# A change to a kernel

A Trainium2 kernel in raw Bass. Each change is traced through the code before it is run; then its result is given, and at the end why.

## The inputs

From the reference program:

~~~python
D_MODEL = 1024
BATCH = 1
SEQ = 512
DEPTH = 1
HGRN_EXPAND = 128
HGRN_WIDTH = D_MODEL
HGRN_HEADS = HGRN_WIDTH // HGRN_EXPAND
HGRN_HEAD_V = HGRN_WIDTH // HGRN_HEADS
HGRN_CHUNK = 16
POOL_WINDOWS = (2, 4, 8, 16)
POOL_GROUPS = len(POOL_WINDOWS)
POOL_WIDTH = D_MODEL
POOL_GROUP_DIM = POOL_WIDTH // POOL_GROUPS
D_FF = 4 * D_MODEL
IN_COLS = 4 * HGRN_WIDTH + POOL_WIDTH + 2 * D_MODEL
DEEPNORM_ALPHA = (2.0 * DEPTH) ** 0.25
DEEPNORM_BETA = (8.0 * DEPTH) ** -0.25
LN_EPS = 1e-5
RMS_EPS = 1e-6
DEPTH_2 = 2
HEAD_DIM = 64
FOX_HEADS = 8
RET_HEADS = 8
FOX_WIDTH = FOX_HEADS * HEAD_DIM
RET_WIDTH = RET_HEADS * HEAD_DIM
EVEN_MIX_WIDTH = FOX_WIDTH + RET_WIDTH
FOX_Q_BLOCK = 128
RET_CHUNK = 128
EVEN_SIZES = (FOX_WIDTH, FOX_WIDTH, FOX_WIDTH, FOX_HEADS, RET_WIDTH, RET_WIDTH, RET_WIDTH, EVEN_MIX_WIDTH)
EVEN_IN = sum(EVEN_SIZES)
EVEN_SPLITS = tuple(int(v) for v in np.cumsum(EVEN_SIZES)[:-1])
NSA_HEADS = 16
NSA_KV_GROUPS = 4
N_BRANCH = 3
CMP_BLOCK = 32
def setup_inputs(seed=0):
    out = dict(first_inputs(seed))
    for name, value in second_inputs(seed + 1).items():
        if name != "x":
            out[name + "_2"] = value
    return out
def setup_inputs(seed=0):
    import zlib
    import numpy as np
    out = dict(_drawn_inputs(seed))
    spreads = {}
    factors = {'lb_logits': 5.079,
     'hgrn_norm_g': 6.294,
     'pool_scale': 3.667,
     'even_b_f_2': 41.875,
     'even_gn_g_2': 2.906,
     'odd_norm_g_2': 3.447,
     'odd_b_gate_2': 7.003,
     'odd_pe_k_2': 8.0,
     'odd_pe_v_2': 3.591}
    for name, (base, spread) in spreads.items():
        noise = np.random.default_rng([zlib.crc32(name.encode()), seed]).standard_normal(out[name].shape)
        drawn = base * np.exp(spread * noise) if base else spread * noise
        out[name] = __import__('jax').numpy.asarray(drawn.astype(out[name].dtype))
    for name, factor in factors.items():
        out[name] = (out[name] * factor).astype(out[name].dtype)
    return out
~~~

## The kernel

This version passes the check below. Parts that the changes do not touch are left out, as marked.

~~~python
from contextlib import ExitStack
import numpy as np
import concourse.bass as bass
from concourse import mybir
F32 = mybir.dt.float32
U32 = mybir.dt.uint32
F16 = mybir.dt.float16
BF16 = mybir.dt.bfloat16
ALU = mybir.AluOpType
ACT = mybir.ActivationFunctionType
AX_X = mybir.AxisListType.X
RMAX = bass.bass_isa.ReduceOp.max
P = 128
SEQ = 512
DM = 1024
TT = SEQ // P
KC = DM // P
SLOTW = 256
NSLOT = 3
NHIGH = 3
EXPONENT = 0x7F800000
TOP = 2.0 ** 14
LEAST = 2.0 ** -100
HEADS_H = 8
CH = 16
D_FF = 4 * DM
HD = 64
NH = 16
NG = 4
NC = 31
CMP_HIDDEN = 256
LN_EPS = 1e-5
# ... lines 33 to 38 stand in the diff
    return ((u + 0x7FFF + ((u >> 16) & 1)) >> 16).astype(np.uint16)
def bf16_value(bits):
    return (bits.astype(np.uint32) << 16).view(np.float32)
def packed(bits):
    return np.ascontiguousarray(bits.reshape(P, -1)).view(np.uint32)
def constants():
    p = np.arange(P)
    c = {}
    c["ident"] = np.eye(P, dtype=np.float32)
    c["ones"] = np.ones((P, P), np.float32)
    c["half_mean"] = np.kron(np.eye(2), np.full((HD, HD), 1.0 / HD)).astype(np.float32)
    s, t = p[:, None], p[None, :]
    lv = [(s // CH == t // CH) & (s <= t)]
    for h in (16, 32):
        lv.append((s // (2 * h) == t // (2 * h)) & (s % (2 * h) < h) & (t % (2 * h) >= h))
    c["levels"] = np.stack(lv, 1).astype(np.uint32).reshape(P, 3 * P)
    c["tril_st"] = (s <= t).astype(np.float32)
    c["future"] = ((p[None, :] > p[:, None]) * BIG).astype(np.float32)
    pick = np.zeros((P, 8, P), np.float32)
    slope_row = np.zeros((P, SEQ), np.float32)
    for h in range(NH):
        rest = (-np.float64(slopes()[h]) * np.arange(SEQ)).astype(np.float32)
        for part in range(3):
            at = HD * (h % 2) + 3 * (h // 2) + part
            pick[at, h // 2, :] = 1.0
            slope_row[at] = bf16_value(bf16_bits(rest))
            rest = rest - slope_row[at]
    c["pick"] = packed(bf16_bits(pick))
# ... lines 67 to 78 left out
    c["eps"] = np.tile(np.array([LN_EPS, RMS_EPS, GN_EPS, 1.0, LN_EPS / ALPHA ** 2], np.float32), (P, 1))
# ... lines 80 to 93 left out
def build(nc, a, out):
# ... lines 95 to 97 left out
    with ctx:
# ... lines 99 to 105 left out
        slab = [sb(f"slab{i}", [P, 8, SEQ]) for i in range(6)]
        side = sb("side", [P, 18, SEQ])
        res = side[:, 0:8, :].rearrange("p (t h) n -> p t (h n)", t=TT)
        scr = sb("scr", [P, 6, SEQ])
# ... lines 110 to 121 left out
        gng = sb("gng", [P, 4])
# ... lines 123 to 125 left out
        eps = sb("eps", [P, 5])
# ... lines 127 to 134 left out
        bank = ctx.enter_context(nc.psum_tensor("bank", [P, 8, SEQ], F32))
        ps = [bank[:, i, :] for i in range(8)]
        SA, SB = ps[0:4], ps[4:8]
# ... lines 138 to 250 left out
        dve_chain = sem("dve_chain")
        S = {}
# ... lines 253 to 272 left out
        def s_(name):
            if name in counted:
                return counted[name][0]
            if name not in S:
                S[name] = sem(name)
            return S[name]
# ... lines 279 to 282 left out
            def own(s):
                counts[s] = counts.get(s, 0) + 1
                return counts[s]
            return own
        const_loads = [
# ... lines 288 to 293 left out
            (eps[:, :], cd["eps"]),
# ... lines 295 to 298 left out
            (gng[:, :], a["even_gn_g_2"][0].rearrange("(k p) -> p k", p=P)),
# ... lines 300 to 306 left out
        gain = {
            "ln1": (scr[:, 2:4, :], a["ln1_g"]), "ln1_b": (scr[:, 4:6, :], a["ln1_b"]),
            "ln2": (scr[:, 2:4, :], a["ln2_g"]), "ln2_b": (scr[:, 4:6, :], a["ln2_b"]),
            "rms_e": (slab[1][:, 0:2, :], a["even_norm_g_2"]), "rms_o": (slab[0][:, 0:2, :], a["odd_norm_g_2"]),
            "rms_f": (bytok(slab[4])[:, 2:4, 512:DM], a["final_g_2"].rearrange("(o n) -> o n", o=1)),
        }
        pooledT, mixT, kT, qT, vslab, gateT = slab
        xhalves = halves(xT[:, :, :])
        ghalves = halves(gateT[:, :, :])
        ohalves = {"o1": halves(slab[0][:, :, :]), "oe": halves(slab[2][:, :, :]), "oo": halves(slab[1][:, :, :])}
# ... lines 317 to 321 left out
        def hidden(b):
            x = slab[2 * (b % 2)][:, :, :]
            high = slab[4][:, 4 * (b % 2):4 * (b % 2) + 4, :].rearrange("p k n -> p (k n)").bitcast(F16)
            return x, (high.rearrange("p (k n) -> p k n", k=8), halves(x)[0])
        vtok = bytok(vslab)
        prob = slab[0]
        normed = bytok(slab[5])
# ... lines 329 to 334 left out
        a2 = [slab[2][:, 0:4, :], slab[2][:, 4:8, :]]
        kdup = [slab[3][:, 0:4, :], slab[3][:, 4:8, :]]
# ... lines 337 to 342 left out
        blocks = [slab[1][:, 4 * i:4 * i + 4, :].rearrange("p a n -> p (a n)")[:, 0:16 * NG * NC] for i in (0, 1)]
# ... lines 344 to 355 left out
        def pcmp(h):
            r = h // 8 * 32
            return slab[2][r:r + NC, h % 8, :]
# ... lines 359 to 363 left out
        class Att:
# ... lines 365 to 367 left out
            def q(self, h, t):
                r = h % 2 * HD
                return slab[0][r:r + HD, h // 2, t * P:(t + 1) * P]
            def k(self, h, b, n):
                r = h % 2 * HD
                if self.name == "fox":
                    return slab[0][r:r + HD, 4 + h // 2, 0:n]
# ... lines 375 to 378 left out
            def bias(self, m, e, n):
# ... lines 380 to 383 left out
            def y(self, m):
                return slab[5][:, m, :]
# ... lines 386 to 392 left out
        TPB = ps[4:6]
        OB = ps[6:8]
        def scores(i, e):
            return bank[:, 2 * (i % SCORE_SLOTS) + e, :]
        def probs(i, e, w):
            slot = 2 * (i % PROB_SLOTS) + e
            return scr[:, slot, 0:w] if slot < 6 else side[:, (10, 17)[e], 0:w]
# ... lines 400 to 409 left out
        def ret_buffer(m):
            rows = slab[0][:, 3:8, :] if m % 2 else xT[:, 0:5, :]
# ... lines 412 to 419 left out
        own_place = {
            slot_at("qf", 0): (by_rows(slab[1][:, 2:6, :]), f16_rows(slab[1][:, 6:8, :])),
            slot_at("qf", 1): (by_rows(slab[3][:, 0:4, :]), f16_rows(slab[3][:, 4:6, :])),
# ... lines 423 to 485 left out
        def _(pool):
# ... lines 487 to 489 left out
            for n in range(NSPLIT):
# ... lines 491 to 520 left out
                if n == split_index("vf", 0):
                    pool.wait_ge(s_("qf_mm"), n_("qf_mm", 4))
                    pool.dma_start(slab[3][:, :, :], cd["decay"].rearrange("p (l n) -> p l n", l=8)).then_inc(s_("decay_in"), 16)
# ... lines 524 to 542 left out
        def _(pe):
# ... lines 544 to 722 left out
            def hgrn_ss(h):
# ... lines 724 to 726 left out
                pe.matmul(SB[1][:, :], ones[:, :], scr[:, 3 + h % 2, :], start=True, stop=True).then_inc(s_("hg_ss"), 1)
            def attention(A):
                n, steps, N = A.name, A.steps, len(A.steps)
                for i in range(N + VALUE_LAG):
                    if i < N:
# ... lines 732 to 734 left out
                        for t, c in parts:
                            w = (t + 1) * P
                            for e in range(2):
                                rows, row = A.bias(m, e, w)
# ... lines 739 to 769 left out
                                    mm = pe.matmul(ob[e][:, t * P:(t + 1) * P], A.v(2 * m + e, b, j), turned_probs(s, e)[:, c + j * P:c + (j + 1) * P],
                                                   start=n == "fox" and first and j == 0, stop=True,
                                                   skip_group_check=True)
                        mm.then_inc(s_(n + "_pv"), 1)
            def retention():
                def pair_scores(m):
                    for group, js in enumerate(RET_GROUPS):
                        if m >= 1:
                            pe.wait_ge(s_("rt_ea"), 3 * (m - 1) + group + 1)
                        for j in js:
                            for e in range(2):
                                r = slice(e * HD, e * HD + HD)
                                mm = pe.matmul(ret_scores(e, j), slab[1][r, 4 + m, j * P:(j + 1) * P], slab[1][r, m, j * P:],
                                               start=True, stop=True)
                        mm.then_inc(s_("rt_sc"), 1)
                def values(m):
                    pe.wait_ge(s_("rt_ed"), 3 * m + 3)
                    if m == 0:
                        pe.wait_ge(s_("vr_centred"), 2)
                    if m >= 1:
                        pe.wait_ge(s_("rt_sq"), m)
                        pe.wait_ge(s_("rt_oc"), m)
                    for j in range(TT):
                        for e in range(2):
                            h = 2 * m + e
                            mm = pe.matmul(ps[6][e * HD:e * HD + HD, j * P:], vtok[:, j, 512 + h * HD:512 + (h + 1) * HD],
                                           ret_weights(m, e, j), start=j == 0, stop=j == TT - 1)
                    mm.then_inc(s_("rt_pv"), 1)
# ... lines 798 to 804 stand in the diff
                        pair_scores(m)
                    if m >= 2:
                        variances(m - 2)
                    if m >= 1:
                        values(m - 1)
                variances(3)
            def first_layer(x, i):
                w = slot(("ck", "cv")[x] + str(i))
                if i == 0:
                    pe.wait_ge(s_("blocks"), 2 * x + 2)
                for k in range(KC):
                    c = KC * i + k
                    mm = pe.matmul(hidden_of(x), blocks[x][:, c * NG * NC:(c + 1) * NG * NC], w[:, k, :],
                                   start=c == 0, stop=c == 15)
                mm.then_inc(s_(f"c{'kv'[x]}{i}_mm"), 1)
            def turn_hidden(x):
                pe.wait_ge(s_("hid_tok"), x + 1)
                for m in range(2):
                    mm = pe.transpose(hidden_turned(x)[:, m * NG * NC:(m + 1) * NG * NC], htok[x][:, m * P:(m + 1) * P],
                                      ident[0:NG * NC, 0:NG * NC])
                mm.then_inc(s_("cmp_t"), 1)
            def second_layer(x):
                if x == 0:
                    pe.wait_ge(s_("nsa_in"), NSA_IN)
                pe.wait_ge(s_("hid_there"), x + 1)
                if x == 0:
                    for o in range(2):
                        for m in range(2):
# ... lines 833 to 871 left out
            for t in range(TT):
                pe.wait_ge(x_in[t], 16)
                turn_tile("tr0", res, ps, t)
# ... lines 875 to 922 left out
            feat("wa", 8, ghalves, ps, late=(s_("gated"), 8), nlate=2, between=lambda: hgrn_ss(HEADS_H - 1),
# ... lines 924 to 1002 left out
        def _(act):
# ... lines 1004 to 1008 left out
            def root(name, kind, t):
# ... lines 1010 to 1012 left out
                act.activation(stat[:, t, c:c + 1], stat[:, t, c:c + 1], ACT.Sqrt, bias=eps[:, e:e + 1],
                               scale=sc).then_inc(s_(name + "_r"), 1)
            def squares(name, t, x):
                act.wait_ge(s_(x), t + 1)
                act.activation(scr[:, 0:2, :].rearrange("p a n -> p (a n)"), res[:, t, :], ACT.Square,
                               accum_out=stat[:, t, 17:18]).then_inc(s_(name + "_v"), 1)
            def norms(ln, rms, banks, key, x=None):
                lag = 2 if ln and rms else 1
                for t in range(TT):
# ... lines 1022 to 1027 left out
                    if ln:
                        root(ln, "ln", t)
                    if rms:
                        squares(rms, t, x or ln + "_y")
                        root(rms, "rms", t)
# ... lines 1033 to 1040 left out
            def turned(name, banks, t):
                c = INPUTS.index(name)
                act.wait_ge(s_("x_scale"), c + 1)
                for h in range(2):
                    n = 2 * t + h
                    act.wait_ge(s_(name + "_mm"), n_(name + "_mm", n + 1))
                    act.activation(xhalves[0][:, 4 * h:4 * h + 4, t * P:(t + 1) * P],
                                   banks[n % len(banks)][:, :].rearrange("p (j n) -> p j n", j=4), ACT.Copy,
                                   scale=xsc[:, c:c + 1]).then_inc(s_("x_high"), 1)
            split_before = set()
            def high(i):
                if i < len(stream) and stream[i][0] in SPLIT and i not in split_before:
# ... lines 1053 to 1057 left out
                    act.activation(high_of(i)[:, :, 0:m], loaded(i)[:, :, 0:m], ACT.Copy,
                                   scale=wsc[:, n:n + 1]).then_inc(s_("w_high"), 1)
# ... lines 1060 to 1073 left out
            def rstd(name, kind, t):
# ... lines 1075 to 1077 left out
                act.activation(v, v, ACT.Ln, bias=eps[:, e:e + 1], scale=sc).then_inc(act_chain, 1)
                act.wait_ge(act_chain, own(act_chain))
                act.activation(v, v, ACT.Exp, scale=-0.5).then_inc(s_(name + "_r"), 1)
# ... lines 1081 to 1083 left out
            for t in (2, 3):
                act.wait_ge(x_in[t], 16)
                act.activation(scr[:, 0:2, :].rearrange("p a n -> p (a n)"), res[:, t, :], ACT.Abs, accum_out=xmax[:, t:t + 1]).then_inc(act_chain, 1)
                act.wait_ge(act_chain, own(act_chain))
            act.wait_ge(s_("x_scale"), 1)
            for h in range(2):
                for t in range(TT):
                    act.wait_ge(s_("tr0_mm"), n_("tr0_mm", 2 * t + h + 1))
                    act.activation(xhalves[0][:, 4 * h:4 * h + 4, t * P:(t + 1) * P],
                                   ps[2 * t + h][:, :].rearrange("p (j n) -> p j n", j=4), ACT.Copy,
                                   scale=xsc[:, 0:1]).then_inc(s_("x_high"), 1)
            size_of(1)
            act.wait_ge(s_("pads"), 1)
            for m in range(8):
# ... lines 1098 to 1101 left out
                ev("pool", m, vpad[m % 2][:, CH:], bank=SA[m % 4][:, :], scale=undo("pool", m // 2))
# ... lines 1103 to 1105 left out
            for i in (1, 2):
                act.activation(lbt[:, i, :], lbt[:, i, :], ACT.Exp).then_inc(s_("lb_e"), 1)
                act.wait_ge(s_("lb_e"), own(s_("lb_e")))
            for m in range(8):
                if m % 2 == 0:
                    period("gb", m // 2)
                ev("gb", m, mixT[:, m, :], ACT.Sigmoid, bank=SB[m % 4][:, :], scale=undo("gb", m // 2))
                if m % 2 == 0:
                    following("gb", m // 2)
            for m in range(8):
                if m % 2 == 0:
                    period("f", m // 2)
                ev("f", m, kT[:, m, :], ACT.Sigmoid, bank=SA[m % 4][:, :], scale=undo("f", m // 2))
                if m % 2 == 0:
                    following("f", m // 2)
            period("wp")
            following("wp")
            for m in range(8):
                if m % 2 == 0:
                    period("q", m // 2)
                act.wait_ge(s_("q_mm"), n_("q_mm", m + 1))
                if m >= 2:
                    act.wait_ge(s_("q_ev"), n_("q_ev", m - 1))
                act.activation(scr[:, m % 2, :], SA[m % 4][:, :], ACT.Sigmoid, scale=undo("q", m // 2)).then_inc(s_("q_sg"), 1)
                act.wait_ge(s_("q_sg"), own(s_("q_sg")))
                if m % 2 == 0:
                    following("q", m // 2)
            for n in range(16):
                s, t = divmod(n, TT)
                if t == 0:
                    period("v", s)
                ev("v", n, vtok[:, t, s * SLOTW:(s + 1) * SLOTW], bank=SB[n % 4][:, 0:SLOTW], scale=undo("v", s))
                if t == 1:
                    following("v", s)
# ... lines 1140 to 1145 stand in the diff
                    act.activation(scr[:, 0, :], kT[:, h, :], ACT.Ln, bias=lbt[:, 3, h:h + 1],
                                   scale=lbt[:, 4, h:h + 1]).then_inc(s_("hg_lf"), 1)
                if h >= 2:
                    act.wait_ge(s_("hg_ss"), h - 1)
                    if h >= 3:
                        act.wait_ge(s_("hg_o"), h - 2)
                    act.activation(scr[:, 5, :], SB[1][:, :], ACT.Ln, bias=eps[:, 1:2], scale=1.0 / P).then_inc(s_("hg_ln"), 1)
                if h < HEADS_H:
                    act.wait_ge(s_("hg_G"), h + 1)
                    act.activation(scr[:, 2, :], scr[:, 1, :], ACT.Exp).then_inc(s_("hg_e"), 1)
                    act.activation(scr[:, 0, :], scr[:, 1, :], ACT.Exp, scale=-1.0).then_inc(s_("hg_e"), 1)
                if h >= 2:
                    act.wait_ge(s_("hg_ln"), h - 1)
                    act.activation(scr[:, 5, :], scr[:, 5, :], ACT.Exp, scale=-0.5).then_inc(s_("hg_rs"), 1)
            def hgrn_copies(h):
                p0 = 4 * (h % 2)
                r = 6 * h + 3
                act.wait_ge(s_("hg_lvl"), r + 1)
                act.wait_ge(s_("hg_evd"), 3 * h + 3)
                if h >= 2:
                    act.wait_ge(s_("hg_pv"), h - 1)
                act.activation(diag(prob[0:64, p0:p0 + 4, :].rearrange("p j n -> p (j n)"), 64, 64), SA[r % 4][0:64, :].rearrange("p (j n) -> p j n", j=4)[:, :, 64:P],
                               ACT.Copy).then_inc(s_("hg_eva"), 1)
                act.wait_ge(s_("hg_eva"), own(s_("hg_eva")))
                act.wait_ge(s_("hg_lvl"), r + 2)
                bank = SA[(r + 1) % 4]
                act.activation(prob[:, p0, P:4 * P], bank[:, 0:3 * P], ACT.Copy)
# ... lines 1173 to 1177 left out
            def hgrn_square(h):
# ... lines 1179 to 1181 left out
                act.activation(scr[:, 3 + h % 2, :], SB[0][:, :], ACT.Square).then_inc(s_("hg_sq"), 1)
                act.wait_ge(s_("hg_sq"), own(s_("hg_sq")))
            first_og = first_slot("og")
            for h in range(HEADS_H + 2):
# ... lines 1186 to 1195 left out
                if 1 <= h <= HEADS_H:
                    ev("ga", h - 1, kT[:, h - 1, :], ACT.Sigmoid, bank=SB[3][:, :], scale=undo("ga", (h - 1) // 2))
                if h < HEADS_H:
                    ev("og", h, gateT[:, h, :], ACT.Sigmoid, bank=SB[2][:, :], scale=undo("og", h // 2))
                    high(first_og + h + 1)
                if h >= 2:
                    act.wait_ge(s_("gate_x"), h - 1)
                    act.activation(ghalves[0][:, h - 2, :], qT[:, h - 2, :], ACT.Copy, scale=xsc[:, 1:2]).then_inc(s_("gate_high"), 1)
                if 1 <= h < HEADS_H:
                    hgrn_square(h - 1)
            size_of(slot_at("wa", 2))
            high(slot_at("wa", 2))
            def out_high(name, m, x, made, count):
                if m == 0:
                    act.wait_ge(s_("out_scale"), OUTS.index(name) + 1)
                act.wait_ge(s_(made), n_(made, count))
                act.activation(ohalves[name][0][:, m, :], x, ACT.Copy, scale=xsc[:, out_column(name)]).then_inc(s_("out_high"), 1)
            def out_slots(name):
                for i in range(3):
                    period(name, i)
                    if i < 2:
                        following(name, i)
            for i in range(4):
                if i == 3:
                    for m in (4, 5):
                        out_high("o1", m, mixT[:, m, :], "wa_ev", m + 1)
                period("wa", i)
                if i == 3:
                    out_high("o1", 6, mixT[:, 6, :], "wa_ev", 7)
                following("wa", i)
                if i == 2:
                    for m in range(4):
# ... lines 1228 to 1233 stand in the diff
            def hidden_high(b, q):
                act.wait_ge(s_("hid_scale"), b + 1)
                if b >= 2:
                    act.wait_ge(s_(f"dn{b - 2}_mm"), n_(f"dn{b - 2}_mm", 16))
                x, (high_half, _) = hidden(b)
                rows = slice(2 * q, 2 * q + 2)
                act.activation(high_half[:, rows, :], x[:, rows, :], ACT.Copy, scale=xsc[:, HIDDEN + b:HIDDEN + b + 1]).then_inc(s_("hid_high"), 1)
            for i, (kind, b) in enumerate(MLP):
                split_behind = {1: 0, 2: 1, 4: 2, 6: 3}.get(i)
                if kind == "up":
                    for m in range(8):
                        if m % 2 == 0:
                            period(f"up{b}", m // 2)
                        if m >= 2:
                            act.wait_ge(s_(f"hid{b}"), m - 1)
                        elif b > 0:
                            act.wait_ge(s_(f"hid{b - 1}"), 7 + m)
                        ev(f"up{b}", m, scr[:, m % 2, :], ACT.Relu, bank=(SA, SB)[i % 2][m % 4][:, :], scale=undo(f"up{b}", m // 2))
                        if m % 2 == 0:
                            following(f"up{b}", m // 2)
                        if m < 4 and split_behind is not None:
                            hidden_high(split_behind, m)
                elif b < 3:
                    for m in range(4):
                        period(f"dn{b}", m)
                        if m in (1, 2) and split_behind is not None:
                            hidden_high(split_behind, 2 * m - 2)
                            hidden_high(split_behind, 2 * m - 1)
                        if b == 2 and m == 3:
                            size_of(slot_at("qf", 1))
                            size_of(slot_at("fl", 0))
                        following(f"dn{b}", m)
                        if b == 2 and m == 1:
                            size_of(slot_at("qf", 0))
                        if b == 2 and m == 2:
                            high(slot_at("qf", 0))
            high(slot_at("qf", 1))
            high(slot_at("fl", 0))
            for i in range(3):
                period("dn3", i)
                if i < 2:
                    following("dn3", i)
            norms("ln2", "rms_e", SA, "qf")
            for m in range(4):
                ev("qf", m, slab[0][:, m, :], bank=SB[m][:, :], scale=undo_q("qf", m // 2))
                if m == 1:
                    size_of(slot_at("kf", 1))
            for m in range(4):
                if m % 2 == 0:
                    period("kf", m // 2)
                ev("kf", m, slab[0][:, 4 + m, :], bank=SA[m][:, :], scale=undo("kf", m // 2))
                if m % 2 == 0:
                    following("kf", m // 2)
            for n in range(8):
                s, t = divmod(n, TT)
                if t == 0:
                    period("vf", s)
# ... lines 1291 to 1296 stand in the diff
            act.wait_ge(s_("fl_ev"), own(s_("fl_ev")))
            act.wait_ge(s_("fl_ev"), n_("fl_ev", 1))
            period("qr", 0)
            following("qr", 0)
            act.activation(frow[1], frow[0], ACT.Abs).then_inc(act_chain, 1)
            act.wait_ge(act_chain, own(act_chain))
            act.activation(frow[1], frow[1], ACT.Exp, scale=-1.0).then_inc(act_chain, 1)
            act.wait_ge(act_chain, own(act_chain))
            act.activation(frow[1], frow[1], ACT.Ln, bias=eps[0:8, 3:4]).then_inc(s_("fl_ln"), 1)
            act.wait_ge(s_("fl_ln"), own(s_("fl_ln")))
            period("qr", 1)
            following("qr", 1)
            for i in range(2):
                period("kr", i)
                following("kr", i)
            for n in range(8):
                s, t = divmod(n, TT)
                if t == 0:
                    period("vr", s)
                ev("vr", n, vtok[:, t, 512 + s * SLOTW:512 + (s + 1) * SLOTW], bank=SB[n % 4][:, 0:SLOTW], scale=undo("vr", s))
                if t == 3:
                    following("vr", s)
            act.wait_ge(s_("frow"), 1)
            act.activation(side[HD:HD + 8, 15, :], side[0:8, 15, :], ACT.Copy).then_inc(s_("frow_both"), 1)
            for m in range(8):
                if m % 2 == 0:
                    period("ze", m // 2)
                act.wait_ge(s_("ze_mm"), n_("ze_mm", m + 1))
                if m >= 2:
                    act.wait_ge(s_("ze_ev"), n_("ze_ev", m - 1))
                act.activation(scr[:, m % 2, :], SA[m % 4][:, :], ACT.Sigmoid, scale=undo("ze", m // 2)).then_inc(s_("ze_sg"), 1)
                act.wait_ge(s_("ze_sg"), own(s_("ze_sg")))
                if m % 2 == 0:
                    following("ze", m // 2)
            def attention(A):
                n, steps, N = A.name, A.steps, len(A.steps)
                per, pairs = len(TILES) * A.branches, A.heads // 2
                name = {"fox": "oe", "nsa": "oo"}[n]
                highs = {VALUE_LAG + per * (m + 1) + 1: m for m in range(pairs)}
                for i in range(max(highs) + 1):
                    if i in highs:
                        out_high(name, highs[i], A.y(highs[i]), n + "_y", highs[i] + 1)
                    if TURN_LAG <= i < N + TURN_LAG:
                        s = i - TURN_LAG
                        w = width(steps[s][2])
                        if s >= TURNED_SLOTS:
                            act.wait_ge(s_(n + "_pv"), n_(n + "_pv", s - TURNED_SLOTS + 1))
                        for e in range(2):
                            act.wait_ge(s_(n + f"_tp{e}"), n_(n + f"_tp{e}", s + 1))
                            act.activation(turned_probs(s, e)[:, 0:w], TPB[e][:, 0:w], ACT.Copy).then_inc(s_(n + f"_te{e}"), 1)
                    if i < N:
                        parts = steps[i][2]
                        act.wait_ge(s_(n + "_dm"), n_(n + "_dm", i + 1))
                        for e in range(2):
                            if i >= PROB_SLOTS:
                                act.wait_ge(s_(n + f"_tp{e}"), n_(n + f"_tp{e}", i - PROB_SLOTS + 1))
                            for part, (t, c) in enumerate(parts):
                                cc = slice(c, c + (t + 1) * P)
# ... lines 1355 to 1360 stand in the diff
                for group, js in enumerate(RET_GROUPS):
                    act.wait_ge(s_("rt_sc"), 3 * m + group + 1)
                    if m >= 2:
                        act.wait_ge(s_("rt_pv"), m - 1)
                    w = sum(TT - j for j in js) * P
                    act.activation(ret_buffer(m)[:, :, RET_AT[js[0]]:RET_AT[js[0]] + w], bank[:, 2 * group:2 * group + 2, 0:w],
                                   ACT.Copy).then_inc(s_("rt_ea"), 1)
            def pair_square(m):
                act.wait_ge(s_("rt_pv"), m + 1)
                if m >= 1:
                    act.wait_ge(s_("rt_var"), m)
                act.activation(scr[:, 2, :], ps[6][:, :], ACT.Square).then_inc(s_("rt_sq"), 1)
                if m >= 2:
                    act.wait_ge(s_("yr"), m - 1)
                act.activation(scr[:, m % 2, :], ps[6][:, :], ACT.Copy).then_inc(s_("rt_oc"), 1)
            def pair_root(m):
# ... lines 1377 to 1383 stand in the diff
                if m == 4:
                    out_high("oe", 5, slab[5][:, 5, :], "yr", 2)
                if m >= 2:
                    pair_root(m - 2)
                if m >= 1:
                    pair_square(m - 1)
                if m == 3:
                    out_high("oe", 4, slab[5][:, 4, :], "yr", 1)
            pair_root(3)
# ... lines 1393 to 1398 stand in the diff
                rows = (SA, SB)[x][m][0:HD, :]
                act.activation(a2[x][0:HD, 2 * m, :], rows, ACT.Copy, scale=undo(name, 0)[0:HD, :])
                act.activation(a2[x][HD:P, 2 * m, 0:SEQ - 1], rows[:, 1:SEQ], ACT.Copy, scale=undo(name, 0)[0:HD, :]).then_inc(s_(name + "_ev"), 1)
                act.wait_ge(s_(name + "_ev"), own(s_(name + "_ev")))
            def keys_twice(x, name, m):
                act.wait_ge(s_(name + "_mm"), n_(name + "_mm", m + 1))
                rows = (SA, SB)[x][m][0:HD, :]
                act.activation(kdup[x][0:HD, 2 * m, :], rows, ACT.Copy, scale=undo(name, 0)[0:HD, :])
                act.activation(kdup[x][HD:P, 2 * m, :], rows, ACT.Copy, scale=undo(name, 0)[0:HD, :]).then_inc(s_(name + "_ev"), 1)
                act.wait_ge(s_(name + "_ev"), own(s_(name + "_ev")))
            def hidden_sigmoid(x):
                last = "c" + "kv"[x] + "1_mm"
                act.wait_ge(s_(last), n_(last, 1))
                act.activation(hsig[x], hidden_of(x), ACT.Sigmoid).then_inc(s_("hid_sg"), 1)
                act.wait_ge(s_("hid_sg"), own(s_("hid_sg")))
            def hidden_copy(x):
                act.wait_ge(s_("cmp_t"), x + 1)
                act.activation(hid[x].rearrange("p m n -> p (m n)"), hidden_turned(x), ACT.Copy).then_inc(s_("hid_there"), 1)
                act.wait_ge(s_("hid_there"), own(s_("hid_there")))
            def compressed_exp(g):
                act.wait_ge(s_("cs_d"), g + 1)
                act.activation(csc[g % 2], csc[g % 2], ACT.Exp, scale=-1.0).then_inc(s_("cs_e"), 1)
                act.wait_ge(s_("cs_e"), own(s_("cs_e")))
            def compressed_copy(piece):
                for n in (2 * piece, 2 * piece + 1):
                    act.wait_ge(s_("ct_mm"), n + 1)
                    act.activation(pcmp(n), SB[2 + n % 2][0:NC, :], ACT.Copy).then_inc(s_("ct_ev"), 1)
# ... lines 1426 to 1442 left out
            for t in range(TT):
                if t == 3:
                    period("cv0")
                ev("vs", t, vtok[:, t, 0:256], bank=VBANKS[0][t][:, 0:256], scale=undo("vs", 0))
# ... lines 1447 to 1452 left out
            for t in range(TT):
                if t == 3:
                    period("cv1")
                ev("vw", t, vtok[:, t, 256:512], bank=VBANKS[1][t][:, 0:256], scale=undo("vw", 0))
# ... lines 1457 to 1460 left out
            for m in range(8):
                if m % 2 == 0:
                    period("qo", m // 2)
                ev("qo", m, slab[0][:, m, :], bank=SB[m % 4][:, :], scale=undo_q("qo", m // 2))
                if m == 0:
                    hidden_copy(1)
                if m % 2 == 0:
                    following("qo", m // 2)
                if m == 2:
                    act.wait_ge(s_("gl_ev"), n_("gl_ev", 1))
                    act.activation(gates[:, :, :], gates[:, :, :], ACT.Sigmoid).then_inc(s_("gate"), 1)
                    act.wait_ge(s_("gate"), own(s_("gate")))
                if m == 5:
                    compressed_exp(0)
                if m == 1:
                    period("gl")
                    act.wait_ge(s_("cmp_mm"), 2)
                    for half in vcmp:
                        ins = act.activation(half, SA[3][0:NC, 0:256], ACT.Copy)
                    ins.then_inc(s_("cmp_ev"), 1)
                    act.wait_ge(s_("cmp_ev"), own(s_("cmp_ev")))
                    following("gl")
            for m in range(8):
                if m % 2 == 0:
                    period("zo", m // 2)
                act.wait_ge(s_("zo_mm"), n_("zo_mm", m + 1))
                if m >= 2:
                    act.wait_ge(s_("zo_ev"), n_("zo_ev", m - 1))
                act.activation(scr[:, m % 2, :], ZBANKS[m % 4][:, :], ACT.Sigmoid, scale=undo("zo", m // 2)).then_inc(s_("zo_sg"), 1)
                act.wait_ge(s_("zo_sg"), own(s_("zo_sg")))
                compressed_copy(m)
                if m % 2 == 0:
# ... lines 1493 to 1500 stand in the diff
            own = counter()
            def scale_of(e, sc, inv, factor):
                dve.tensor_scalar(e, e, LEAST, None, ALU.max).then_inc(dve_chain, 1)
                dve.wait_ge(dve_chain, own(dve_chain))
                dve.tensor_scalar(e.bitcast(U32), e.bitcast(U32), EXPONENT, None, ALU.bitwise_and).then_inc(dve_chain, 1)
                dve.wait_ge(dve_chain, own(dve_chain))
                if factor is None:
                    dve.tensor_scalar(inv, e, 1.0 / TOP, None, ALU.mult)
                else:
                    dve.tensor_scalar(inv, e, 1.0 / TOP, factor, ALU.mult, ALU.mult)
                dve.reciprocal(sc, e).then_inc(dve_chain, 1)
                dve.wait_ge(dve_chain, own(dve_chain))
                return dve.tensor_scalar(sc, sc, TOP, None, ALU.mult)
            def input_scale(name):
                c = slice(INPUTS.index(name), INPUTS.index(name) + 1)
                scale_of(xexp[:, c], xsc[:, c], xinv[:, c], None).then_inc(s_("x_scale"), 1)
                dve.wait_ge(s_("x_scale"), own(s_("x_scale")))
            def out_low(name, m, x):
                dve.wait_ge(s_("out_high"), 8 * OUTS.index(name) + m + 1)
                dve.scalar_tensor_tensor(ohalves[name][1][:, m, :], x, xsc[:, out_column(name)], ohalves[name][0][:, m, :],
                                         ALU.mult, ALU.subtract).then_inc(s_("out_low"), 1)
            def out_scale(name, factor=None):
                c = out_column(name)
                scale_of(xexp[:, c], xsc[:, c], xinv[:, c], factor).then_inc(s_("out_scale"), 1)
                dve.wait_ge(s_("out_scale"), OUTS.index(name) + 1)
            def merged_scale():
                c, first = out_column("o1"), split_index("wa", 0)
# ... lines 1528 to 1618 left out
            def layer_norm_end(name, t, scaled):
# ... lines 1620 to 1622 left out
                dve.reciprocal(stat[:, t, 16:17], stat[:, t, 16:17]).then_inc(dve_chain, 1)
                dve.wait_ge(dve_chain, own(dve_chain))
                dve.scalar_tensor_tensor(x, x, stat[:, t, 16:17], gain[name + "_b"][0], ALU.mult, ALU.add).then_inc(s_(name + "_y"), 1)
            def rms_norm(name, dst, t):
                dve.wait_ge(s_(name + "_r"), t + 1)
                dve.reciprocal(stat[:, t, 17:18], stat[:, t, 17:18]).then_inc(dve_chain, 1)
# ... lines 1629 to 1740 left out
            for h in range(2):
                for t in range(TT):
                    dve.wait_ge(s_("x_high"), 4 * h + t + 1)
                    dve.scalar_tensor_tensor(xhalves[1][:, 4 * h:4 * h + 4, t * P:(t + 1) * P],
                                             ps[2 * t + h][:, :].rearrange("p (j n) -> p j n", j=4), xsc[:, 0:1],
# ... lines 1746 to 1795 left out
            for m in range(8):
# ... lines 1797 to 1799 left out
                dve.scalar_tensor_tensor(qT[:, m, :], SA[m % 4][:, :], undo_q("q", m // 2), scr[:, m % 2, :], ALU.mult,
# ... lines 1801 to 1810 left out
            dve.reciprocal(mx, mx).then_inc(dve_chain, 1)
# ... lines 1812 to 1829 left out
            def hgrn_levels(h):
# ... lines 1831 to 1847 left out
                dve.tensor_copy(segdec[:, 0, :], by(scr[:, 2, :], 32)[:, :, CH - 1]).then_inc(dve_chain, 1)
                segdec_there = own(dve_chain)
                dve.tensor_tensor(Q[0], Q[0], scr[:, 2, :], ALU.mult)
                dve.tensor_tensor(kT[:, h, :], kT[:, h, :], scr[:, 0, :], ALU.mult).then_inc(s_("hg_lv"), 1)
# ... lines 1852 to 1874 left out
            def hgrn_cumulate(h):
# ... lines 1876 to 1878 left out
                dve.tensor_tensor_scan(scr[:, 1, :], segment[:, :], scr[:, 0, :], 0.0, ALU.mult, ALU.add).then_inc(s_("hg_G"), 1)
# ... lines 1880 to 1892 left out
            def hgrn_out(h):
                dve.wait_ge(s_("hg_rs"), h + 1)
                dve.scalar_tensor_tensor(qT[:, h, :], SB[0][:, :], ng[:, h:h + 1], scr[:, 5, :], ALU.mult, ALU.mult)\
# ... lines 1896 to 1923 left out
            for m in range(8):
# ... lines 1925 to 1928 left out
                dve.scalar_tensor_tensor(kT[:, m, :], ps[m][:, :], undo("wa", m // 2), kT[:, m, :], ALU.mult, ALU.mult).then_inc(dve_chain, 1)
# ... lines 1930 to 1946 left out
            for i, (kind, b) in enumerate(MLP):
                split_behind = {1: 0, 2: 1, 4: 2, 6: 3}.get(i)
                if kind == "up":
                    if split_behind is not None:
                        hidden_scale(split_behind)
                    for m in range(8):
# ... lines 1953 to 1957 left out
                        dve.tensor_tensor(hidden(b)[0][:, m, :], scr[:, m % 2, :], scr[:, m % 2, :], ALU.mult).then_inc(s_(f"hid{b}"), 1)
# ... lines 1959 to 1971 left out
            def decayed(name, banks, o):
                for m in range(4):
# ... lines 1974 to 1976 left out
                    dve.scalar_tensor_tensor(slab[1][:, o + m, :], banks[m][:, :], undo(name, m // 2), slab[3][:, o + m, :],
# ... lines 1978 to 2001 left out
            def silu(name, dst, banks, behind=None):
                for m in range(8):
# ... lines 2004 to 2006 left out
                    dve.scalar_tensor_tensor(dst[:, m, :], banks[m % 4][:, :], undo(name, m // 2), scr[:, m % 2, :], ALU.mult,
# ... lines 2008 to 2013 left out
            dve.tensor_reduce(xmax[:, 2:3], gng[:, :], AX_X, ALU.max, apply_absolute_value=True)
            def bound_behind(name, row):
                dve.wait_ge(s_(name + "_ev"), n_(name + "_ev", row + 1))
                gate_bound(name, slab[5], row)
# ... lines 2018 to 2029 left out
            silu("ze", slab[5], SA, with_each)
            bound_behind("ze", 7)
            def attention(A):
# ... lines 2033 to 2036 left out
                for i in range(max(lows) + 1):
# ... lines 2038 to 2052 left out
                    if 1 <= i < N + 1:
                        s = i - 1
                        dve.wait_ge(s_(n + "_ex"), n_(n + "_ex", s + 1))
                        m, b, parts = steps[s]
                        c = 4 * (s % 4)
                        cols_of = slice(c, c + 2 * len(parts))
                        dve.reciprocal(trec[:, cols_of], tsum[:, cols_of]).then_inc(dve_chain, 1)
                        dve.wait_ge(dve_chain, own(dve_chain))
                        for e in range(2):
                            h = 2 * m + e
                            for part, (t, c) in enumerate(parts):
                                pr = probs(s, e, SEQ)[:, c:c + (t + 1) * P]
                                if n == "fox":
                                    ins = dve.tensor_scalar(pr, pr, pair_stat(trec, s, part, e), None, ALU.mult)
                                else:
                                    ins = dve.tensor_scalar(pr, pr, pair_stat(trec, s, part, e), gates[:, t, 3 * h + 1 + b:3 * h + 2 + b],
                                                            ALU.mult, ALU.mult)
                            ins.then_inc(s_(n + "_pn"), 1)
                    if VALUE_LAG + 1 <= i <= N + VALUE_LAG and (i - VALUE_LAG - 1) % per == per - 1:
                        pair_out(A, (i - VALUE_LAG - 1) // per)
            def pair_out(A, m):
                n = A.name
                dve.wait_ge(s_(n + "_pv"), n_(n + "_pv", len(TILES) * A.branches * (m + 1)))
                ob = OB[m % 2]
                dve.tensor_tensor(A.y(m), ob[:, :], slab[5][:, m, :], ALU.mult).then_inc(s_(n + "_y"), 1)
                dve.wait_ge(s_(n + "_y"), own(s_(n + "_y")))
            def retention_out(m):
                dve.wait_ge(s_("rt_oc"), m + 1)
                if m >= 1:
                    dve.wait_ge(s_("yr"), m)
# ... lines 2083 to 2090 stand in the diff
                for group, js in enumerate(RET_GROUPS):
                    dve.wait_ge(s_("rt_ea"), 3 * m + group + 1)
                    for j in js:
                        blocks_of = ret_buffer(m)[:, :, RET_AT[j]:RET_AT[j] + P]
                        ins = dve.tensor_tensor(blocks_of, blocks_of, tril[:, :].unsqueeze(1).to_broadcast([P, 2, P]), ALU.mult)
                    ins.then_inc(s_("rt_ed"), 1)
            for m in range(4):
                ret_mask(m)
                if m >= 2:
                    retention_out(m - 2)
            out_low("oe", 4, slab[5][:, 4, :])
            out_low("oe", 5, slab[5][:, 5, :])
            retention_out(2)
            retention_out(3)
            out_low("oe", 6, slab[5][:, 6, :])
            out_low("oe", 7, slab[5][:, 7, :])
            norm_bound("rms_o")
            add_and_norm("oe", SA, 1.0, None, "rms_o", normed, SB, "kc")
            def add_positions(x, name):
                for m in range(2):
                    g = slice(2 * m, 2 * m + 2)
                    dve.wait_ge(s_(name + "_ev"), n_(name + "_ev", m + 1))
                    dve.wait_ge(s_(name + "_half"), m + 1)
                    rows = a2[x][:, g, :]
                    taken = bass.AP(tensor=rows.tensor, offset=rows.offset, ap=[list(rows.ap[0]), [2, 16], [SEQ, 2], [16, NC]])
                    pe_of = petab[x]
                    spread = bass.AP(tensor=pe_of.tensor, offset=pe_of.offset, ap=[list(pe_of.ap[0]), [1, 16], [0, 2], [0, NC]])
                    made = blocks[x].rearrange("p (c g n) -> p c g n", c=16, g=NG)[:, :, g, :]
# ... lines 2119 to 2179 left out
            def compressed_end(g):
# ... lines 2181 to 2186 left out
                dve.reciprocal(rc, sm).then_inc(dve_chain, 1)
# ... lines 2188 to 2213 left out
            silu("zo", slab[5], ZBANKS, {m: lambda m=m: behind_gate(m) for m in range(8)})
# ... lines 2215 to 2239 left out
~~~

## The check

Each version is built for the chip and then run in the instruction-level simulator with its race detector on. The run must end, and the outputs must be finite and agree with the reference within bounds. A version can fail by a data race, a semaphore race, a deadlock, NaN or inf, wrong values, a read of memory that it has not written, or a refusal by the build. The simulator fills memory that was never written with NaN and refuses most reads of bytes that still belong to an earlier tile.

## Change 1, to the kernel above

~~~diff
--- before.py
+++ after.py
@@ -33,6 +33,8 @@
 RMS_EPS = 1e-6
 GN_EPS = 1e-5
 ALPHA = 2.0 ** 0.25
+LN_EXP = "natural_log_exp_and_others"
+SQRT = "sqrt_and_others"
 BIG = 1e30
 def bf16_bits(x):
     u = np.ascontiguousarray(x, np.float32).view(np.uint32).astype(np.uint64)
@@ -798,7 +800,7 @@
                 def variances(m):
                     pe.wait_ge(s_("rt_sq"), m + 1)
                     if m >= 1:
-                        pe.wait_ge(s_("rt_rs"), m)
+                        pe.wait_ge(s_("rt_ln"), m)
                     pe.matmul(ps[7][:, :], half_mean[:, :], scr[:, 2, :], start=True, stop=True).then_inc(s_("rt_var"), 1)
                 for m in range(5):
                     if m < 4:
@@ -1140,6 +1142,7 @@
             act.wait_ge(s_("q_ev"), n_("q_ev", 8))
             act.wait_ge(s_("lb"), 1)
             def hgrn_gates(h):
+                act.preload_act_table_set(LN_EXP)
                 if h < HEADS_H:
                     if h >= 1:
                         act.wait_ge(s_("hg_k1"), h)
@@ -1228,6 +1231,7 @@
                         out_high("o1", m, mixT[:, m, :], "wa_ev", m + 1)
             out_high("o1", 7, mixT[:, 7, :], "wa_ev", 8)
             out_slots("o1")
+            act.preload_act_table_set(SQRT)
             norms("ln1", None, SB, "up0")
             for t in range(TT):
                 act.activation(res[:, t, :], res[:, t, :], ACT.Copy, scale=ALPHA).then_inc(s_("res_scaled"), 1)
@@ -1291,6 +1295,7 @@
                 ev("vf", n, vtok[:, t, s * SLOTW:(s + 1) * SLOTW], bank=SB[n % 4][:, 0:SLOTW], scale=undo("vf", s))
                 if t == 1:
                     following("vf", s)
+            act.preload_act_table_set(LN_EXP)
             act.wait_ge(s_("fl_mm"), n_("fl_mm", 1))
             ins = act.activation(frow[0], SA[0][0:8, :], ACT.Identity, bias=bf_[:, 0:1], scale=undo("fl", 0)[0:8, :])
             ins.then_inc(s_("fl_ev"), 1)
@@ -1355,6 +1360,7 @@
                                 ins = act.activation(probs(i, e, SEQ)[:, cc], scores(i, e)[:, cc], ACT.Exp, scale=-1.0,
                                                      bias=pair_stat(tmin, i, part, e), accum_out=pair_stat(tsum, i, part, e))
                         ins.then_inc(s_(n + "_ex"), 1)
+            act.preload_act_table_set(LN_EXP)
             act.wait_ge(s_("ze_ev"), n_("ze_ev", 8))
             attention(FOX)
             def ret_copies(m):
@@ -1377,7 +1383,10 @@
                 act.wait_ge(s_("rt_var"), m + 1)
                 if m >= 2:
                     act.wait_ge(s_("yr"), m - 1)
-                act.activation(scr[:, 3 + 2 * (m % 2), :], ps[7][:, :], ACT.Sqrt, bias=eps[:, 2:3]).then_inc(s_("rt_rs"), 1)
+                root = scr[:, 3 + 2 * (m % 2), :]
+                act.activation(root, ps[7][:, :], ACT.Ln, bias=eps[:, 2:3]).then_inc(s_("rt_ln"), 1)
+                act.wait_ge(s_("rt_ln"), own(s_("rt_ln")))
+                act.activation(root, root, ACT.Exp, scale=-0.5).then_inc(s_("rt_rs"), 1)
             for m in range(5):
                 if m < 4:
                     ret_copies(m)
@@ -1393,6 +1402,7 @@
             out_high("oe", 6, slab[5][:, 6, :], "yr", 3)
             out_high("oe", 7, slab[5][:, 7, :], "yr", 4)
             out_slots("oe")
+            act.preload_act_table_set(SQRT)
             norms(None, "rms_o", SB, "kc", x="oe_x")
             def block_rows(x, name, m):
                 act.wait_ge(s_(name + "_mm"), n_(name + "_mm", m + 1))
@@ -1493,8 +1503,10 @@
                     following("zo", m // 2)
                 if m in (0, 2, 4):
                     compressed_exp(m // 2 + 1)
+            act.preload_act_table_set(LN_EXP)
             attention(NSA)
             out_slots("oo")
+            act.preload_act_table_set(SQRT)
             norms(None, "rms_f", None, None, x="oo_x")
         @block.vector
         def _(dve):
@@ -2083,8 +2095,6 @@
                 dve.scalar_tensor_tensor(scr[:, 4, :], scr[:, m % 2, :], gng[:, m:m + 1], slab[5][:, 4 + m, :], ALU.mult, ALU.mult)
                 dve.wait_ge(s_("rt_rs"), m + 1)
                 root = scr[:, 3 + 2 * (m % 2), :]
-                dve.reciprocal(root, root).then_inc(dve_chain, 1)
-                dve.wait_ge(dve_chain, own(dve_chain))
                 dve.tensor_tensor(slab[5][:, 4 + m, :], scr[:, 4, :], root, ALU.mult).then_inc(s_("yr"), 1)
             attention(FOX)
             def ret_mask(m):
~~~

### Trace

1. The hunks in order.
 - Constants: adds the strings `LN_EXP` and `SQRT`.
 - PE `variances(m)`: the wait moves from `rt_rs` to a new semaphore `rt_ln`; the bank is `ps[7]`.
 - `hgrn_gates`: adds a table preload at its top.
 - Before `norms("ln1", ...)`: adds a `SQRT` preload.
 - Before the `fl_mm` wait: adds an `LN_EXP` preload.
 - Before `attention(FOX)` on ACT: adds an `LN_EXP` preload.
 - `pair_root(m)`: one Sqrt becomes Ln then Exp, in `scr[:, 3 + 2 * (m % 2), :]`, with `rt_ln` and `rt_rs`.
 - Before the `rms_o` norms: adds a `SQRT` preload.
 - Around `attention(NSA)`: adds an `LN_EXP` preload before it and a `SQRT` preload after `out_slots("oo")`.
 - DVE `retention_out(m)`: removes `reciprocal(root, root)`, its `dve_chain` increment and the wait on it.

2. Are the preloads a danger to values? They take a set name and touch no tensor. Ln and Exp sit together in `natural_log_exp_and_others`; the Trainium skill's page on ScalarE activation LUTs names that set as having both, says cheap functions fill every set, and says the compiler back end places a load before any activation that needs one. So the Sigmoid in `ev("ga", ...)` after a preload in `hgrn_gates` still gets its own load. The call `preload_act_table_set` itself is not defined in the printed lines, so whether the builder accepts it cannot be read here. Nothing printed speaks against it, and this place stays at that.

3. Can `rt_ln` be met by the wrong increment, or never? The only increment is `act.activation(root, ps[7][:, :], ACT.Ln, bias=eps[:, 2:3]).then_inc(s_("rt_ln"), 1)`. For m = 0, 1, 2, 3 it reaches 1, 2, 3, 4. `own(s_("rt_ln"))` is called once per increment and gives the same 1, 2, 3, 4, so ACT waits for precisely the Ln it just issued. PE waits for m in `variances(m)`: 1, 2, 3 for m = 1, 2, 3. Only one engine increments and it increments by one, so the counts agree.

4. Does the earlier release of `ps[7]` open a bank conflict? PE writes `ps[7]` in `variances(m)`. The remaining reader is the Ln of `pair_root(m - 1)`; the Exp reads only `root`, in SBUF. When `rt_ln` stands at m, Ln number m - 1 has completed, so the matmul for m cannot overlap it. `scr[:, 2, :]` is still covered by `rt_sq` on PE and by `rt_var` in `pair_square`. The release on `rt_ln` is sufficient.

5. Are the Ln, the Exp and DVE's read of `root` ordered? Ln writes `root`, then `act.wait_ge(s_("rt_ln"), own(s_("rt_ln")))`, then Exp rewrites it in place and raises `rt_rs`. DVE waits `rt_rs` at m + 1 before reading. On re-use, m = 2 writes `scr[:, 3]` again after `act.wait_ge(s_("yr"), m - 1)`, that is `yr` at 1, raised by the multiply of m = 0. For m = 3 the row is 5 and the wait is 2. The root row is ordered in both directions.

6. Is the arithmetic the same? Before: sqrt(var + eps), then a reciprocal, then a multiply. After: exp(-0.5 * ln(var + eps)), then a multiply. These are equal, and eps keeps the Ln argument positive for a mean of squares. Both functions are approximated, but the same Ln/Exp form already serves `hgrn_gates`. The operands are legal: ACT reads PSUM and SBUF and writes SBUF. Values give no fault by themselves.

7. What else did the removed DVE lines hold up? The lines now run:
 `dve.scalar_tensor_tensor(scr[:, 4, :], scr[:, m % 2, :], gng[:, m:m + 1], slab[5][:, 4 + m, :], ALU.mult, ALU.mult)`
 `dve.wait_ge(s_("rt_rs"), m + 1)`
 `dve.tensor_tensor(slab[5][:, 4 + m, :], scr[:, 4, :], root, ALU.mult).then_inc(s_("yr"), 1)`
 The first writes `scr[:, 4, :]` and carries no `then_inc`. The last reads `scr[:, 4, :]`. Before the change, `reciprocal` stood between them, incremented `dve_chain`, and DVE waited for it; the queue being strict FIFO, that wait came after the scalar_tensor_tensor had finished as well. The removed pair therefore guarded the reciprocal's output and also the `scr[:, 4, :]` product. What guards the second now?

8. Could `rt_rs` stand in for it? `rt_rs` is raised by ACT's Exp in `pair_root(m)`, which waits `rt_ln` (ACT itself), `rt_var` at m + 1 (PE, after `rt_sq` at m + 1, ACT again), and for m >= 2 `yr` at m - 1, raised by an earlier `retention_out`. None of these follows the scalar_tensor_tensor of the same m.
 - m = 0: `pair_root(0)` needs `rt_var` at 1 and nothing from DVE's `retention_out(0)`. `rt_rs` may already be 1 when DVE reaches the wait.
 - m = 2: the `yr` wait is 1, from m = 0. That says nothing of the product of m = 2.
 - m = 3: the `yr` wait is 2, from m = 1. Same result.
 The wait can pass while the product is still being written.

9. Does program order on DVE suffice? The Trainium skill's VectorE page says that the drain after an instruction does not make a same-engine read-after-write safe, and measured the last columns of a tile just written as stale when the next instruction reads it with no semaphore. One intervening instruction was seen to remove the staleness, but here there is none: `root = scr[...]` is a Python name, and the semaphore wait is handled by the sequencer alone. The write and the read are adjacent over the same 512 columns. This is an unordered write and read of `scr[:, 4, :]`, on every one of the four trips.

10. The remaining accesses of that function, briefly. The product of trip m + 1 overwriting `scr[:, 4, :]` waits `yr` at m + 1, so it follows the earlier multiply. The `slab[5][:, 4 + m, :]` input is read by the first instruction and rewritten by the second, a write after a read on the same engine that the removed wait had also covered. The `dve_chain` count loses one increment and one `own` together, so later waits still match their increments. No deadlock arises from the removal.

11. Weighing. The preloads, `rt_ln`, `ps[7]` and the Ln/Exp arithmetic hold as far as printed. The removed wait leaves `scr[:, 4, :]` written and read by two adjacent DVE instructions with no semaphore between, on every schedule. The forecast is that the race detector reports this data race, first in `retention_out(0)`; stale values would only be its consequence. The unseen preload builder call is the lesser doubt.

Verdict before the run: it fails with a data race (chance of passing: 5 in 100).

### Result

The version failed with a data race.

~~~text
RaceCondition: Single-core race (core 0)
READ(scr) without proper synchronization with prior op WRITE(scr) which is DVE instruction #1316, but this READ is only synchronized with DVE instructions through #1307.
Prior Instruction I-15821 : DVE TensorScalarPtr wait:S[rt_oc]>=1 out=[dt.float32@scr_set+2048:[[3072, 128], [1, 512]]] in=[dt.float32@scr_set:[[3072, 128], [1, 512]], dt.float32@gng_set:[[4, 128], [1, 1]], dt.float32@slab5_set+2048:[[4096, 128], [1, 512]]] op0=AluOpType.mult reverse0=False op1=AluOpType.mult reverse1=False apply_transpose=False is_tensor_scalar_addr=False is_scalar_tensor_tensor=True is_tensor_tensor_scan=False negate_second_output=False 
Current Instruction I-15823 : DVE TensorTensor wait:S[rt_rs]>=1 out=[dt.float32@slab5_set+2048:[[4096, 128], [1, 512]]] in=[dt.float32@scr_set+2048:[[3072, 128], [1, 512]], dt.float32@scr_set+1536:[[3072, 128], [1, 512]]] op=AluOpType.mult  update:S[yr]++1
~~~

## Trying a fix

Steps 7 to 9 found this fault. DVE #1316, I-15821, writes `scr[:, 4, :]` (`scr_set+2048`) after `rt_oc` reaches 1; I-15823 reads it after only `rt_rs`, synchronised through #1307. The product needs its own increment and wait, on `dve_chain`, before the multiply.

~~~diff
--- before.py
+++ after.py
@@ -2093,5 +2093,6 @@
                 if m >= 1:
                     dve.wait_ge(s_("yr"), m)
-                dve.scalar_tensor_tensor(scr[:, 4, :], scr[:, m % 2, :], gng[:, m:m + 1], slab[5][:, 4 + m, :], ALU.mult, ALU.mult)
+                dve.scalar_tensor_tensor(scr[:, 4, :], scr[:, m % 2, :], gng[:, m:m + 1], slab[5][:, 4 + m, :], ALU.mult, ALU.mult).then_inc(dve_chain, 1)
+                dve.wait_ge(dve_chain, own(dve_chain))
                 dve.wait_ge(s_("rt_rs"), m + 1)
                 root = scr[:, 3 + 2 * (m % 2), :]
~~~

Each trip now raises `dve_chain` once and waits for exactly that count, so the product has landed before the multiply reads it. One increment and one `own` replace the removed pair, which keeps later counts aligned. The product waits for nothing new, so no cycle of waits arises. `rt_rs` still orders the root. The remaining risk is a second fault that the race hid, or the table preloads, whose builder is not printed; both seem small. Chance of passing: 88 in 100.

The patched version passed the check.

The run confirms that the product's own increment and wait close the race, and that the table preloads and the new `rt_ln` order pass the build and the simulator; the patched version was not run on a chip. The patch cures the fault with no more order than that read needs. It gives up no part of the change: the reciprocal stays removed, and only a `dve_chain` increment and its wait return. The printed lines show no second place to mend.

## Why change 1 failed

A DVE read of what the preceding DVE instruction wrote needs a wait on a semaphore that follows the write, or an explicit drain. Before the change, the wait after `dve.reciprocal(root, root)` supplied it for the product too.

A chip may be exposed too (not run): the Trainium skill's VectorE page says that the drain does not make a same-engine read-after-write safe. Its measured cases are a just-written `[P,1]` statistic used as a per-partition scalar and a copy of a just-written tile's tail; a read of the whole row, as here, is not among them.

The trace in hindsight. Steps 7 to 9 decided it, and they hold: the removed wait had also guarded `scr[:, 4, :]`, `rt_rs` does not follow the product, and DVE program order is not enough. Step 9 leaves out that the measured read of a tile was of its tail alone. Step 2 left open whether the builder accepts `preload_act_table_set`; the failing version was built and simulated, and the patched version with the same preloads passes, so that doubt is settled for the build and the simulator.

To carry over. When a DVE instruction and its semaphore wait are removed because their own result is no longer needed, check which earlier unsignalled DVE writes that wait also covered, and whether any remaining wait before their first read follows from them.
